# A change to a kernel

A Trainium2 kernel in raw Bass. Each change is traced through the code before it is run; then its result is given, and at the end why.

## The inputs

From the reference program:

~~~python
D_MODEL = 1024
BATCH = 1
SEQ = 1024
DEPTH = 2
QBLOCK = 128
WINDOW = 128
EPS = 1e-6
ROPE_THETA = 10000.0
MLA_HEADS = D_MODEL // 128
MLA_Q_RANK = D_MODEL // 4
MLA_KV_RANK = D_MODEL // 8
MLA_NOPE = 64
MLA_ROPE = 32
MLA_V = 64
SWA_HEADS = D_MODEL // 128
SWA_KV_HEADS = SWA_HEADS // 4
SWA_HEAD_DIM = 64
FOX_HEADS = D_MODEL // 64
FOX_HEAD_DIM = 64
FOX_WIDTH = FOX_HEADS * FOX_HEAD_DIM
FORGET_BIAS_INIT = 2.0
EVEN_WIDTH = MLA_HEADS * MLA_V + SWA_HEADS * SWA_HEAD_DIM
EVEN_SPLITS = (MLA_Q_RANK, MLA_KV_RANK, MLA_ROPE, SWA_HEADS * SWA_HEAD_DIM,
               SWA_KV_HEADS * SWA_HEAD_DIM, SWA_KV_HEADS * SWA_HEAD_DIM, EVEN_WIDTH)
ODD_SPLITS = (FOX_WIDTH, FOX_WIDTH, FOX_WIDTH, FOX_HEADS, FOX_WIDTH)
N_EVEN = (DEPTH + 1) // 2
N_ODD = DEPTH // 2
DEPTH_2 = 1
MIX_WIDTH = D_MODEL
MLSTM_WIDTH = D_MODEL // 2
MLSTM_HEADS = 4
MLSTM_HEAD_DIM = MLSTM_WIDTH // MLSTM_HEADS
CHUNK = 64
CONV_WIDTH = 4
POOL_WIDTH = MIX_WIDTH - MLSTM_WIDTH
MEM_LEN = 256
def setup_inputs(seed=0):
    out = dict(first_inputs(seed))
    for name, value in second_inputs(seed + 1).items():
        if name != "x":
            out[name + "_2"] = value
    return out
def setup_inputs(seed=0):
    import zlib
    import numpy as np
    out = dict(_drawn_inputs(seed))
    spreads = {}
    factors = {'e_g_in': 3.056,
     'e_g_q_a': 8.0,
     'e_g_kv_a': 8.0,
     'e_sinks': 36.514,
     'b_i_2': 64.0,
     'head_norm_g_2': 4.912,
     'router_bias_2': 2.912,
     'ln_moe_b_2': 2.853,
     'o_g_in': 8.0,
     'o_b_f': 5.364,
     'pool_scale_2': 3.677}
    for name, (base, spread) in spreads.items():
        noise = np.random.default_rng([zlib.crc32(name.encode()), seed]).standard_normal(out[name].shape)
        drawn = base * np.exp(spread * noise) if base else spread * noise
        out[name] = __import__('jax').numpy.asarray(drawn.astype(out[name].dtype))
    for name, factor in factors.items():
        out[name] = (out[name] * factor).astype(out[name].dtype)
    return out
~~~

## The kernel

This version passes the check below. Parts that the changes do not touch are left out, as marked.

~~~python
from contextlib import ExitStack
import concourse.bass as bass
from concourse import mybir
F32 = mybir.dt.float32
BF16 = mybir.dt.bfloat16
I32 = mybir.dt.int32
U32 = mybir.dt.uint32
ALU = mybir.AluOpType
ACT = mybir.ActivationFunctionType
AXX = mybir.AxisListType.X
MUL, ADD, SUB, MAX, MIN = ALU.mult, ALU.add, ALU.subtract, ALU.max, ALU.min
S = 1024
# ... lines 13 to 72 left out
def program(nc, x, positions, e_g_in, e_w_in, e_g_q_a, e_w_q_up, e_g_kv_a, e_w_kv_up, e_sinks, e_w_out,
# ... lines 74 to 78 left out
    with ctx:
# ... lines 80 to 247 left out
            V.wait_ge(d_pos, 16)
            vs(vec.tensor_copy(posf, posi[:, :]))
            vs.done()
            for t in range(NT):
                vs(vec.tensor_scalar(ang3[:, t, :], CST[:, C_IF:C_IF + 16], posf[:, t:t + 1], None, MUL))
            vs.done()
            vs(vec.tensor_scalar(kk, ang, 1.0 / TWO_PI, MAGIC, MUL, ADD))
        def dve_angles_2():
            vs.done()
            vs(vec.tensor_scalar(kk, kk, MAGIC, None, SUB))
            for c in (C1, C2, C3):
                vs.done()
                vs(vec.scalar_tensor_tensor(ang, kk, -c, ang, MUL, ADD))
            vs.done()
            vs(vec.tensor_scalar(sa, ang, -3.1415925, 3.1415925, MAX, MIN))
            vs(vec.tensor_scalar(kk, ang, PI / 2, None, ADD))
            vs.done()
            vs(vec.tensor_scalar(ang, kk, PI, -TWO_PI, ALU.is_gt, MUL))
            vs.done()
            vs(vec.tensor_tensor(kk, kk, ang, ADD))
            vs.done()
            vec.tensor_scalar(kk, kk, -3.1415925, 3.1415925, MAX, MIN).then_inc(angles_done.sem, 1)
        def dve_sines():
            V.wait_ge(sin_done, 1)
            vs(vec.tensor_scalar(sinT[:, :, 0:16], sinT[:, :, 16:32], -1.0, None, MUL))
            vs.done()
        def act_tables():
            C.wait_ge(angles_done, 1)
            act.activation(sinT[:, :, 16:32], tiled(sa, 8), ACT.Sin)
            act.activation(cosT[:, :, 0:16], tiled(kk, 8), ACT.Sin)
            act.activation(cosT[:, :, 16:32], tiled(kk, 8), ACT.Sin).then_inc(sin_done.sem, 1)
        def turn_tile(src, n, b4=4, b5=5):
            for half in range(2):
                view = bank(b4 if half == 0 else b5)
                for j in range(4):
                    k = 4 * half + j
                    m = tr(view[:, 128 * j:128 * j + 128], src[:, 128 * k:128 * k + 128])
                m.then_inc(n.sem, 1)
        def rope(dst, src, tmp, t, heads):
            co = cosT[:, t:t + 1, :].to_broadcast([128, heads, 32])
            s0 = sinT[:, t:t + 1, 0:16].to_broadcast([128, heads, 16])
            s1 = sinT[:, t:t + 1, 16:32].to_broadcast([128, heads, 16])
            vs(vec.tensor_tensor(tmp[:, :, 0:16], src[:, :, 16:32], s0, MUL))
            vs(vec.tensor_tensor(tmp[:, :, 16:32], src[:, :, 0:16], s1, MUL))
            vs(vec.tensor_tensor(dst, src, co, MUL))
            vs.done()
            return vec.tensor_tensor(dst, dst, tmp, ADD)
        def pe_entry():
            P.wait_ge(d_c, 16)
            P.wait_ge(const_done, 3)
            for i in range(NT + 2):
                if i < NT:
                    P.wait_ge(xn_done, i + 1)
                    P.wait_ge(ht_a, i)
                    P.wait_ge(ht_v, i)
                    turn_tile(XN[i % 2], x_turned)
                if 1 <= i <= NT:
                    t = i - 1
                    if t == 0:
                        landed(P, "latents")
                    P.wait_ge(ht_a, t + 1)
                    P.wait_ge(ht_v, t + 1)
                    P.wait_ge(lat_normed, t - 1)
                    for k in range(NK):
                        m = mm(bank(6 + t % 2)[:, 0:416], HT[:, k, 128 * t:128 * t + 128], wA[:, k, :], k == 0, k == 7)
                    m.then_inc(lat_proj.sem, 1)
                if i >= 2:
                    t = i - 2
                    P.wait_ge(lat_normed, t + 1)
                    P.wait_ge(lat_out, t - 1)
                    tb, cn = bank(t % 2), CN[t % 2]
                    for j in range(3):
                        tr(tb[:, 128 * j:128 * j + 128], cn[:, 128 * j:128 * j + 128])
                    tr(tb[0:32, 384:512], cn[:, 384:416]).then_inc(lat_turned.sem, 1)
        def act_entry_squares(t):
            C.wait_ge(d_x[t % 3], 16 * (t // 3 + 1))
            C.wait_ge(x_turned, 2 * t - 2)
            act.activation(XN[t % 2], XB[t % 3], ACT.Square, scale=1.0 / 32.0,
                           accum_out=ent[t % 3][:, 0:1]).then_inc(sq_done.sem, 1)
        def act_entry():
# ... lines 328 to 335 stand in the diff
                    C.wait_ge(lat_turned, t - 1)
                    lb, cn, s = bank(6 + t % 2), CN[t % 2], an2[t % 3]
                    act.activation(cn[:, 0:256], lb[:, 0:256], ACT.Square, scale=1.0 / 16.0, accum_out=s[:, 0:1])
                    act.activation(cn[:, 256:384], lb[:, 256:384], ACT.Square, scale=128.0 ** -0.5,
                                   accum_out=s[:, 1:2]).then_inc(lat_sq.sem, 1)
# ... lines 341 to 346 stand in the diff
            V.wait_ge(sq_done, t + 1)
            vec.tensor_scalar(ent[t % 3][:, 1:2], ent[t % 3][:, 0:1], EPS, None, ADD).then_inc(eps_done.sem, 1)
        def dve_entry_norm(t):
            V.wait_ge(pow_done, t + 1)
            vec.scalar_tensor_tensor(XN[t % 2], XB[t % 3], ent[t % 3][:, 2:3], GN, MUL, MUL).then_inc(xn_done.sem, 1)
        def dve_entry():
            dve_constants()
            dve_entry_variance(0)
            V.wait_ge(d_ge, 16)
            dve_entry_norm(0)
            for i in range(NT + 3):
# ... lines 358 to 365 stand in the diff
                    vec.tensor_scalar(s[:, 2:4], s[:, 0:2], EPS, None, ADD).then_inc(lat_eps.sem, 1)
                if i < NT:
                    V.wait_ge(x_turned, 2 * i + 2)
                    vec.tensor_copy(HT[:, 4:8, 128 * i:128 * i + 128], tiled(bank(5), 4)).then_inc(ht_v.sem, 1)
                if i >= 3:
                    t = i - 3
                    tb = bank(t % 2)
                    V.wait_ge(lat_turned, t + 1)
                    vec.tensor_copy(OT[:, 6:8, 128 * t:128 * t + 128], tiled(tb[:, 0:256], 2))
                    vec.tensor_copy(CKVT[:, 128 * t:128 * t + 128], tb[:, 256:384])
# ... lines 376 to 391 stand in the diff
            G.wait_ge(const_done, 1)
            G.wait_ge(eps_done, 1)
            root(ent[0][:, 2:3], ent[0][:, 1:2]).then_inc(pow_done.sem, 1)
            for i in range(NT + 2):
                if i < NT - 1:
                    s = ent[(i + 1) % 3]
                    G.wait_ge(eps_done, i + 2)
                    root(s[:, 2:3], s[:, 1:2]).then_inc(pow_done.sem, 1)
                if i >= 2:
                    s = an2[(i - 2) % 3]
                    G.wait_ge(lat_eps, i - 1)
                    root(s[:, 4:6], s[:, 2:4]).then_inc(lat_root.sem, 1)
        QT8 = tiled(scr(0, 8192), 8)
        KA = [scr(32 + 4 * i, 1024) for i in range(4)]
        QTOK = [scr(48, 1024), scr(52, 1024)]
        q_proj, v_out, q_roped = event("q_projected"), event("q_and_v_out"), event("q_roped")
        q_turned, qt_a, qt_v = event("q_turned"), event("q_turned_by_act"), event("q_turned_by_dve")
        kpe_done = event("k_rope_copied")
        for e in (q_proj, v_out, q_roped, qt_a, qt_v):
            e.block(NT)
        q_turned.block(2 * NT)
        kpe_done.block(4)
        queries_over = over(v_out, qt_a, qt_v, kpe_done, q_turned)
        def pe_queries():
            meet(P, entry_over)
            landed(P, "up")
            for i in range(NT + 1):
                if i < NT:
                    P.wait_ge(v_out, i - 1)
                    sb, gb = bank(2 * (i % 2), 2), bank(6 + i % 2)
                    for n in range(2):
                        for k in range(2):
                            mm(sb[:, 512 * n:512 * n + 384], CQT[:, k, 128 * i:128 * i + 128],
                               wqk[:, k, 384 * n:384 * n + 384], k == 0, k == 1)
                    mm(gb, CKVT[:, 128 * i:128 * i + 128], wkv[:, 512:1024], True, True).then_inc(q_proj.sem, 1)
                if i == NT:
                    P.wait_ge(v_out, NT)
                    for j in range(4):
                        pe_mla_first(j)
                if i >= 1:
                    t = i - 1
                    P.wait_ge(q_roped, t + 1)
                    P.wait_ge(qt_a, t)
                    P.wait_ge(qt_v, t)
                    for half in range(2):
                        tb = bank(4 + half)
                        for j in range(4):
                            h = 4 * half + j
                            m = tr(tb[0:96, 128 * j:128 * j + 128], QTOK[t % 2][:, 96 * h:96 * h + 96])
                        m.then_inc(q_turned.sem, 1)
        def act_queries():
            meet(C, entry_over)
            for i in range(NT + 1):
                if i < NT:
                    C.wait_ge(q_proj, i + 1)
                    C.wait_ge(q_turned, 2 * i - 2)
                    sb, gb, qt = bank(2 * (i % 2), 2), bank(6 + i % 2), QTOK[i % 2]
                    for n in range(2):
                        act.activation(qt[:, 384 * n:384 * n + 384], sb[:, 512 * n:512 * n + 384], ACT.Copy, scale=MSC)
                    act.activation(VM[:, i, :], gb, ACT.Copy, scale=0.5).then_inc(v_out.sem, 1)
                if i >= 1:
                    t = i - 1
                    C.wait_ge(q_turned, 2 * t + 1)
                    act.activation(QT8[0:96, 0:4, 128 * t:128 * t + 128], tiled(bank(4)[0:96, :], 4),
                                   ACT.Copy).then_inc(qt_a.sem, 1)
        def dve_queries():
            meet(V, entry_over)
            for i in range(NT + 1):
                if i < NT:
                    V.wait_ge(v_out, i + 1)
                    q3 = tiled(QTOK[i % 2][:, 0:768], 8)[:, :, 64:96]
                    tmp = tiled(QTOK[i % 2][:, 768:1024], 8)
                    co = cosT[:, i:i + 1, :].to_broadcast([128, 8, 32])
                    s0 = sinT[:, i:i + 1, 0:16].to_broadcast([128, 8, 16])
                    s1 = sinT[:, i:i + 1, 16:32].to_broadcast([128, 8, 16])
                    vs(vec.tensor_tensor(tmp[:, :, 0:16], q3[:, :, 16:32], s0, MUL))
                    vs(vec.tensor_tensor(tmp[:, :, 16:32], q3[:, :, 0:16], s1, MUL))
                    vs.done()
                    vs(vec.tensor_tensor(q3, q3, co, MUL))
                    vs.done()
# ... lines 472 to 931 left out
        def pe_out(st, w, names, before, more=None, ahead=None):
# ... lines 933 to 1861 left out
        def dve_out_ln(st, before, xb, gains, stored, per=16):
# ... lines 1863 to 1885 left out
        def act_out_ln(st, before, ahead=None):
# ... lines 1887 to 2711 left out
~~~

## The check

Each version is built for the chip and then run in the instruction-level simulator with its race detector on. The run must end, and the outputs must be finite and agree with the reference within bounds. A version can fail by a data race, a semaphore race, a deadlock, NaN or inf, wrong values, a read of memory that it has not written, or a refusal by the build. The simulator fills memory that was never written with NaN and refuses most reads of bytes that still belong to an earlier tile.

## Change 1, to the kernel above

~~~diff
--- before.py
+++ after.py
@@ -328,8 +328,6 @@
             act_entry_squares(0)
             act_entry_squares(1)
             for i in range(NT + 2):
-                if i == 2:
-                    act_tables()
                 if i >= 2:
                     t = i - 2
                     C.wait_ge(lat_proj, t + 1)
@@ -341,6 +339,8 @@
                 if i < NT:
                     C.wait_ge(x_turned, 2 * i + 1)
                     act.activation(HT[:, 0:4, 128 * i:128 * i + 128], tiled(bank(4), 4), ACT.Copy).then_inc(ht_a.sem, 1)
+                if i == 2:
+                    act_tables()
                 if 1 <= i < NT - 1:
                     act_entry_squares(i + 1)
         def dve_entry_variance(t):
@@ -358,8 +358,8 @@
                 if i < NT - 1:
                     dve_entry_variance(i + 1)
                 if i == 2:
+                    dve_angles_2()
                     V.wait_ge(d_g, 48)
-                    dve_sines()
                 if 2 <= i <= NT + 1:
                     s = an2[(i - 2) % 3]
                     V.wait_ge(lat_sq, i - 1)
@@ -376,16 +376,16 @@
                     vec.tensor_copy(KPT[:, 128 * t:128 * t + 128], tb[0:32, 384:512]).then_inc(lat_out.sem, 1)
                 if i < NT - 1:
                     dve_entry_norm(i + 1)
-                if i == 0:
+                if i == 1:
                     dve_angles_1()
-                if i == 1:
-                    dve_angles_2()
                 if 2 <= i <= NT + 1:
                     t = i - 2
                     lb, cn, s = bank(6 + t % 2), CN[t % 2], an2[t % 3]
                     V.wait_ge(lat_root, t + 1)
                     vec.scalar_tensor_tensor(cn[:, 0:256], lb[:, 0:256], s[:, 4:5], gq, MUL, MUL)
                     vec.scalar_tensor_tensor(cn[:, 256:384], lb[:, 256:384], s[:, 5:6], gkv, MUL, MUL)
+                    if i == 2:
+                        dve_sines()
                     rope(tiled(cn[:, 384:416], 1), tiled(lb[:, 384:416], 1), tiled(cn[:, 416:448], 1), t,
                          1).then_inc(lat_normed.sem, 1)
         def pool_entry():
~~~

### Trace

1. The diff, in order.
 - ACT, `act_entry`: `act_tables()` at `i == 2` moves from the loop top to after the `HT[:, 0:4, ...]` copy and before `act_entry_squares(i + 1)`. It touches `angles_done`, `sin_done`, `sinT`, `cosT`, `sa`, `kk`.
 - DVE, `dve_entry` at `i == 2`: `dve_sines()` leaves the place after `V.wait_ge(d_g, 48)`, and `dve_angles_2()` arrives before that wait, after `dve_entry_variance(i + 1)`.
 - DVE, later: `dve_angles_1()` goes from `i == 0` to `i == 1`, and `dve_angles_2()` leaves `i == 1`.
 - DVE, at `i == 2`: `dve_sines()` now stands between the two `cn` normalisations and `rope`.

2. Do the new sines still precede their readers? `rope` for t = 0 reads `sinT[:, t:t+1, 0:16]`, written by `dve_sines`, which ends in `vs.done()`. `dve_sines` first takes `V.wait_ge(sin_done, 1)`, and the increment sits on the last of three ACT Sin instructions. The first reader is after both, so the values are in place if the code gets that far.

3. Do the angles keep their internal order? `dve_angles_1` ends on the write of `kk` at the end of trip 1. `dve_angles_2` opens with `vs.done()` before reading `kk`. Its last instruction increments `angles_done`. No operand shape or engine changes, so data flow closes here as well.

4. Who raises `sq_done`? Among the printed lines only `act_entry_squares(t)`, by 1 per call, at `.then_inc(sq_done.sem, 1)`. NT is 8 (1024 rows in 128-row tiles). ACT calls it for t = 0 and t = 1 before the loop, then `if 1 <= i < NT - 1: act_entry_squares(i + 1)`: nothing at i = 0, t = 2 at i = 1, t = 3 at i = 2. The count is therefore 3 when ACT enters trip 2.

5. ACT trip 2, after the change. It waits `lat_proj` 1 and issues the latent squares for t = 0. It waits `x_turned` 5, copies `HT` for tile 2, then runs `act_tables()`, whose first line is `C.wait_ge(angles_done, 1)`. Only after that comes `act_entry_squares(3)`. Can ACT reach the tables at all? PE turns tile 2 after `xn_done` 3, given by `dve_entry_norm(2)` at the end of DVE trip 1, so `x_turned` reaches 6, and ACT arrives. It then stands at `angles_done` with `sq_done` at 3.

6. DVE trips 0 and 1. Trip 0 calls `dve_entry_variance(1)`, waiting `sq_done` 2, which is met before the ACT loop. Trip 1 calls `dve_entry_variance(2)`, waiting `sq_done` 3, met by ACT's trip 1. Then come the HT copy, `dve_entry_norm(2)` and `dve_angles_1()`. No step of trip 1 gives `angles_done` any more.

7. DVE trip 2. The first statement is `if i < NT - 1: dve_entry_variance(i + 1)`, that is t = 3, with `V.wait_ge(sq_done, t + 1)` = 4. `dve_angles_2()`, the only printed source of `angles_done`, follows it. Does another engine supply the fourth increment? Step 4 gives only `act_entry_squares(3)`, which step 5 places behind `angles_done`. So DVE waits on ACT for `sq_done` 4 while ACT waits on DVE for `angles_done` 1. The Trainium skill's PSUM page states that ScalarE and VectorE queues are strict FIFO, so neither later instruction can overtake its queue's blocked wait.

8. Did the earlier order have this cycle? There `dve_angles_2()` ended DVE's trip 1, ahead of the wait for `sq_done` 4, and needed nothing beyond the trip 1 events. ACT's tables were released without trip 2 of DVE. The removed ordering is exactly what broke the loop.

9. Remaining places. A later trip, say i = 5, has no table call: ACT issues squares(6) freely and DVE waits `sq_done` 7. The last squares are t = 7 at i = 6, matching `dve_entry_variance(7)` at i = 6. The fault is confined to trip 2. Pool's `eps_done` waits and PE's `xn_done` 4 only stall behind it.

10. Weighing. The dataflow moves in steps 2 and 3 hold, but the cycle in step 7 is met on every schedule, at the start of DVE's third trip, before any output is made. The forecast is that the run stops with ACT at `angles_done` and DVE at `sq_done`.

Verdict before the run: it deadlocks (chance of passing: 2 in 100).

### Result

The version deadlocked.

~~~text
DeadlockException: Deadlock detected!
simulate(): machine quiescent with 47 timeline(s) still parked — deadlock:
  core 0 I-11829: parked on SemWait { wait: SyncWait { sync_type: semaphore, id: 106, ant_name: Some("squares_summed"), wait_mode: sem_ge_imm, wait_value: Some(4), wait_reg: None }, receive_overhead_ns: 7 }
  core 0 I-16601: parked on SemWait { wait: SyncWait { sync_type: semaphore, id: 107, ant_name: Some("variance"), wait_mode: sem_ge_imm, wait_value: Some(4), wait_reg: None }, receive_overhead_ns: 35 }
[cut]
~~~

## Trying a fix

Step 7 found this cycle: "squares_summed" at 4 is DVE's `sq_done` wait in `dve_entry_variance(3)`; "variance" at 4 is likely Pool's `eps_done` wait behind it. The repair issues `act_entry_squares(3)` before ACT waits on `angles_done`, which also keeps the tables behind the HT copy.

~~~diff
--- before.py
+++ after.py
@@ -340,8 +340,8 @@
                     C.wait_ge(x_turned, 2 * i + 1)
                     act.activation(HT[:, 0:4, 128 * i:128 * i + 128], tiled(bank(4), 4), ACT.Copy).then_inc(ht_a.sem, 1)
+                if 1 <= i < NT - 1:
+                    act_entry_squares(i + 1)
                 if i == 2:
                     act_tables()
-                if 1 <= i < NT - 1:
-                    act_entry_squares(i + 1)
         def dve_entry_variance(t):
             V.wait_ge(sq_done, t + 1)
~~~

ACT's squares for tile 3 need only `x_turned` 4 and the tile's load, so `sq_done` reaches 4, DVE passes to `dve_angles_2()`, and the tables then release `dve_sines()` before `rope`. No count changes. The remaining risk is scratch behind `ang`, `kk` or `sa`, whose layout is not printed and whose use now ends later. A pass is likely. Chance of passing: 90 in 100.

The patched version passed the check.

The run confirms that `act_entry_squares(3)` ahead of `act_tables()` cures the deadlock, in the simulator; it was not run on a chip. No wait or count is added. Given up is only the tables' place before the squares of tile 3; they still follow the HT copy, and all DVE moves stay. The cycle could also be opened on DVE's side. The scratch layout named in the forecast remains unseen.

## Why change 1 failed

Two in-order engines deadlock when each waits for a signal that the other gives only after its own wait. The rule comes from the code's order, plus the skill's statement that the ScalarE and VectorE queues are strict FIFO. Before the change `dve_angles_2()` stood in DVE's trip 1, ahead of the wait that closes the cycle. A chip would wait for ever on the same semaphores (not run).

The trace in hindsight. The cause was right. Step 7 decided it, with the count from step 4 and ACT's order from step 5. The patched version supports this: it leaves `dve_angles_2()` in trip 2, swaps only ACT's two calls and passes. Step 9 is wrong on where PE stands: at `i == 2` PE first takes `P.wait_ge(lat_normed, t + 1)` for 1, which DVE gives only with `rope` in its blocked trip 2, so PE does not get as far as `xn_done` 4. The verdict does not rest on that. The passing run also shows that the later place of `dve_sines()`, examined in step 2, is sound in the simulator.

To carry over. When a move on one in-order engine puts a wait ahead of a signal that the engine gives, whether the wait or the signal was moved, check that the awaited increment does not depend, directly or through other engines, on that later signal, counting the semaphores at that trip.
